# A change to a kernel

A Trainium2 kernel in Tile. Each change is traced through the code before it is run; then its result is given, and at the end why.

## The inputs

From the reference program:

~~~python
D_MODEL = 1024
BATCH = 1
SEQ = 512
DEPTH = 2
CHUNK = 64
N_EVEN = (DEPTH + 1) // 2
N_ODD = DEPTH // 2
A_WIDTH = D_MODEL // 2
A_KEY = 128
A_HEADS = A_WIDTH // A_KEY
A_VAL = A_WIDTH // A_HEADS
B_WIDTH = D_MODEL // 2
B_HEAD = 64
B_HEADS = B_WIDTH // B_HEAD
B_DECAY_LORA = 32
B_AAA_LORA = 32
B_GATE_LORA = 96
B_SHIFT_COLS = 3 * B_WIDTH + B_DECAY_LORA + B_AAA_LORA + B_GATE_LORA
EVEN_IN = 4 * A_WIDTH + B_SHIFT_COLS
C_WIDTH = D_MODEL // 4
C_GROUP = 16
C_GROUPS = C_WIDTH // C_GROUP
C_STATE = 64
D_WIDTH = D_MODEL - C_WIDTH
D_HEADS = 4
D_HEAD = D_WIDTH // D_HEADS
D_CONV = 4
ODD_IN = C_WIDTH + 4 * D_WIDTH + 2 * D_HEADS
FFN_HIDDEN = ((8 * D_MODEL // 3 + 255) // 256) * 256
RMS_EPS = 1e-6
GN_EPS = 64e-5
M_INIT = -1e30
F32 = jnp.float32
kernel_name = "hybrid_hgrn2_rwkv7_s5_mlstm_trunk"
_first_inputs = setup_inputs
_narrow_inputs = setup_inputs
~~~

The reference program's inputs, by name, type and shape:

~~~text
x: float32 [1, 512, 1024]
norm_mix: float32 [2, 1024]
norm_ffn: float32 [2, 1024]
norm_final: float32 [1024]
w_in_even: float32 [1, 1024, 3744]
w_out_even: float32 [1, 1024, 1024]
lb_table: float32 [3, 512]
a_norm: float32 [1, 512]
b_mu: float32 [1, 1696]
b_w0: float32 [1, 512]
b_w2: float32 [1, 32, 512]
b_a0: float32 [1, 512]
b_a2: float32 [1, 32, 512]
b_g2: float32 [1, 96, 512]
b_kk: float32 [1, 512]
b_ka: float32 [1, 512]
b_rk: float32 [1, 512]
b_ln_w: float32 [1, 512]
b_ln_b: float32 [1, 512]
w_in_odd: float32 [1, 1024, 3336]
w_out_odd: float32 [1, 1024, 1024]
c_lam_re: float32 [1, 16, 64]
c_lam_im: float32 [1, 16, 64]
c_log_step: float32 [1, 16]
c_b_re: float32 [1, 16, 64, 16]
c_b_im: float32 [1, 16, 64, 16]
c_c_re: float32 [1, 16, 16, 64]
c_c_im: float32 [1, 16, 16, 64]
c_d: float32 [1, 256]
c_glu_w: float32 [1, 256, 256]
c_glu_b: float32 [1, 256]
d_conv_q: float32 [1, 4, 768]
d_conv_k: float32 [1, 4, 768]
d_i_bias: float32 [1, 4]
d_f_bias: float32 [1, 4]
d_norm: float32 [1, 768]
ffn_gate: float32 [2, 1024, 2816]
ffn_up: float32 [2, 1024, 2816]
ffn_down: float32 [2, 2816, 1024]
~~~

## The kernel

This version passes the check below. Parts that the changes do not touch are left out, as marked.

~~~python
import math
from contextlib import ExitStack
import numpy as np
import concourse.bass as bass
import concourse.tile as tile
from concourse import mybir
from concourse._compat import with_exitstack
F32 = mybir.dt.float32
F32R = mybir.dt.float32r
U32 = mybir.dt.uint32
AF = mybir.ActivationFunctionType
ALU = mybir.AluOpType
ADD, SUB, MUL, MAX, MIN = ALU.add, ALU.subtract, ALU.mult, ALU.max, ALU.min
P = 128
SEQ = 512
DM = 1024
KD = DM // P
HID = 2816
KH = HID // P
RMS_EPS = 1e-6
GN_EPS = 64e-5
HALF = (slice(0, 64), slice(64, 128))
KAPPA = math.exp(-0.5)
_PSPEC = [
    ("g_mix0", 8), ("g_ffn0", 8), ("g_mix1", 8), ("g_ffn1", 8), ("g_fin", 8),
    ("lb0", 4), ("lb1", 4), ("lb2", 4), ("a_norm", 4),
    ("mu_r", 4), ("mu_k", 4), ("mu_v", 4), ("mu_l0", 1), ("mu_l1", 1),
    ("w0", 4), ("a0", 4), ("kk", 4), ("ka", 4), ("rk", 4), ("ln_w", 4), ("ln_b", 4),
    ("c_d", 2), ("glu_b", 2),
    ("cq", 24), ("ck", 24), ("d_norm", 6), ("gate_b", 1),
]
PCOL = {}
_n = 0
for _name, _w in _PSPEC:
    PCOL[_name] = _n
    _n += _w
NPAR = _n
C_ID = 0
C_M7 = 128
C_BO = C_M7 + 6 * 128
C_MST = C_BO + 128
C_I2 = C_MST + 128
NCON = C_I2 + 64
C2_SEL = 0
C2_NEG = 128
NCON2 = 256
def _constants():
    c = np.zeros((P, NCON), np.float32)
    c[:, C_ID:C_ID + P] = np.eye(P)
    s = np.arange(P)[:, None]
    t = np.arange(P)[None, :]
    c[:, C_M7:C_M7 + P] = (s == t) | ((s % 2 == 0) & (t == s + 1))
    for l, n in enumerate((32, 16, 8, 4, 2)):
        m = (s // (2 * n) == t // (2 * n)) & (s % (2 * n) < n) & (t % (2 * n) >= n)
        c[:, C_M7 + (l + 1) * P:C_M7 + (l + 2) * P] = m
    c[:, C_BO:C_BO + P] = s // 64 == t // 64
    tt = np.arange(64)[None, :]
    c[:, C_MST:C_MST + 64] = (s % 64) < tt
    c[:, C_MST + 64:C_MST + 128] = (s % 64) <= tt
    c[:, C_I2:C_I2 + 64] = (s % 64) == tt
    c2 = np.zeros((P, NCON2), np.float32)
    for h in range(4):
        c2[h, C2_SEL + (64, 0, 96, 32)[h]] = 1.0
    c2[:, C2_NEG:] = np.where(s > t, -1e30, 0.0)
    return c, c2
def _mlstm_perm():
    p = []
    for h in range(4):
        p += list(range(h * 192, h * 192 + 128))
    for h in range(4):
        p += list(range(h * 192 + 128, h * 192 + 192))
    return np.array(p)
def _cols(w, cols):
    a = w[:, cols]
    k, n = a.shape
    a = a.reshape(k // P, P, n // P, P)
    return np.ascontiguousarray(a.transpose(2, 1, 0, 3).reshape(n // P, P, k))
def _rows(w, cols, per):
    a = w[:, cols]
    k, n = a.shape
    a = a.reshape(k // (P * per), per, P, n)
    return np.ascontiguousarray(a.transpose(0, 2, 1, 3).reshape(k // (P * per), P, per * n))
def _layout(i):
# ... lines 84 to 87 left out
    def put(name, v):
        v = v.reshape(-1, P).T
        par[:, PCOL[name]:PCOL[name] + v.shape[1]] = v
# ... lines 91 to 109 left out
    o["par"] = par
    o["con"], o["con2"] = _constants()
    we = i["w_in_even"][0]
    b0 = 2048
# ... lines 114 to 148 left out
    o["wS"] = _cols(wo, 2560 + pm)
    g = np.zeros((DM, P), np.float32)
    g[:, 0:4] = wo[:, 3328:3332]
    g[:, 32:36] = wo[:, 3332:3336]
    o["wG"] = _cols(g, np.arange(P))
    w1 = i["w_out_odd"][0]
    w1 = w1[np.r_[np.arange(256), 256 + pm]].reshape(KD, P, DM)
    o["wO1a"] = _cols(w1[[0, 1, 2, 3, 6]].reshape(-1, DM), np.arange(DM))
    o["wO1b"] = np.ascontiguousarray(_cols(w1[[4, 5, 7]].reshape(-1, DM), np.arange(DM)).reshape(4, 2, P, 384)
                                     .transpose(0, 2, 1, 3).reshape(4, P, 768))
    def gp(a):
        return a.reshape(8, 2 * 64, *a.shape[2:])
    s5 = np.zeros((P, 24 + 4 * 128), np.float32)
    s5[:, 0:8] = gp(i["c_lam_re"][0]).T
    s5[:, 8:16] = gp(i["c_lam_im"][0]).T
    s5[:, 16:24] = np.repeat(i["c_log_step"][0].reshape(8, 2), 64, axis=1).T
    for j, n in enumerate(("c_b_re", "c_b_im")):
        s5[:, 24 + j * 128:24 + (j + 1) * 128] = gp(i[n][0]).transpose(1, 0, 2).reshape(P, 128)
    for j, n in enumerate(("c_c_re", "c_c_im")):
        a = i[n][0].transpose(0, 2, 1)
        s5[:, 280 + j * 128:280 + (j + 1) * 128] = gp(a).transpose(1, 0, 2).reshape(P, 128)
    o["s5"] = s5
    o["glu"] = _cols(i["c_glu_w"][0], np.arange(256)).transpose(1, 0, 2).reshape(P, 512).copy()
    return o
PRM = {'a': 2, 'b': 14, 'c': (0, 1, 2, 3), 'seq': ['L', 'P0', 'P1', 'H0', 'P2', 'P3', 'H1', 'H2', 'H3'], 'm': {}, 'prog': [[('F', 'P1')], [('rwp', 0, 0), ('F', 'H0')], [('inv', 0, 0), ('rwp', 0, 1)], [('inv', 0, 1), ('rwd', 0, 0), ('F', 'P3')], [('rwd', 0, 1), ('rwp', 1, 0), ('F', 'H1')], [('inv', 1, 0), ('rwp', 1, 1), ('F', 'H2')], [('inv', 1, 1), ('rwd', 1, 0), ('F', 'H3')]], 'e': 0.3, 'k': 10.0, 'hb': (0, 1, 2, 3), 'ha': (0, 1, 2, 3), 'hk': (0, 1, 2, 3), 'dq': 'gggg'}
@with_exitstack
def trunk(ctx: ExitStack, tc: tile.TileContext, A, out, dbg=None, start=0):
    nc = tc.nc
    V, S, G, T = nc.vector, nc.scalar, nc.gpsimd, nc.tensor
    PS = bass.MemoryType.PSUM
    def tap(name, ap):
        if dbg is not None and name in dbg:
            nc.sync.dma_start(dbg[name], ap)
    class Pools:
        def __init__(self):
            self.st = ExitStack()
        def pool(self, name, bufs=1, **kw):
            return self.st.enter_context(tc.tile_pool(name=name, bufs=bufs, **kw))
        def close(self):
            self.st.close()
    WP = 256
    const = ctx.enter_context(tc.tile_pool(name="const", bufs=1))
    whl = ctx.enter_context(tc.tile_pool(name="whl", bufs=2 * 1024 // WP))
    psd = ctx.enter_context(tc.tile_pool(name="psd", bufs=2, space=PS))
    ps0 = ExitStack()
    psm = [ps0.enter_context(tc.tile_pool(name="psm", bufs=3, space=PS))]
    psr = ps0.enter_context(tc.tile_pool(name="psr", bufs=3, space=PS))
    dram = ctx.enter_context(tc.tile_pool(name="dram", bufs=1, space=bass.MemoryType.DRAM))
    NOSYNC = mybir.DependencyInfo(mybir.DependencyClass.NoSync, mybir.DependencyReason.DATA)
    SETS = {AF.Exp: "natural_log_exp_and_others", AF.Ln: "natural_log_exp_and_others",
# ... lines 199 to 201 left out
    def act(o, i, f, bias=0.0, scale=1.0):
        want = SETS.get(f)
        if want is not None and want != epoch["set"]:
            ld = S.preload_act_table_set(want)
            for u in epoch["users"]:
                tc.add_manual_dep(ld.ins, u, NOSYNC, reason="table")
            epoch.update(set=want, load=ld.ins.name, users=[])
        a = S.activation(o, i, f, bias=bias, scale=scale)
        if want is not None:
            tc.add_manual_dep(a.ins, epoch["load"], NOSYNC, reason="table")
            epoch["users"].append(a.ins.name)
    def sigmoid(o, x, nbias=0.0):
        act(o, x, AF.Exp, bias=nbias, scale=-1.0)
        act(o, o, AF.Ln, bias=1.0)
        act(o, o, AF.Exp, scale=-1.0)
    def newton(r_, v, t):
        act(t, r_, AF.Square)
        V.scalar_tensor_tensor(t, v, -0.5, t, MUL, MUL)
        V.scalar_tensor_tensor(r_, t, 1.5, r_, ADD, MUL)
    def mm(o, w, a, start=True, stop=True):
        T.matmul(o, w, a, start=start, stop=stop)
    def mtile(name="m"):
        return psm[-1].tile([P, SEQ], F32, tag="m", name=name)
    def rtile(name="r"):
        return psr.tile([P, SEQ], F32, tag="r", name=name)
    def dtile():
        return psd.tile([P, SEQ], F32, tag="d", name="d")
    def bc(ap, n):
        return ap.unsqueeze(1).to_broadcast([ap.shape[0], n, ap.shape[1]])
    order = []
    if start < 1:
        for s in PRM["seq"]:
            nm, a, b = {"L": ("wB", 0, 2), "P": ("wB", 2, 3), "H": ("wA", 0, 4)}[s[0]]
            a += b * int(s[1:] or 0)
# ... lines 236 to 248 left out
    def onpool(unit, part):
        return PRM["a"] <= unit < PRM["b"] and part in PRM["c"]
    ready = []
    wlast = []
    pos = [0, 0]
    AHEAD = 1
    def wissue():
        nm, u, c0, n = order[pos[1]]
        raw = whl.tile([P, 1024], F32, tag="raw", name="raw", bufs=2)
# ... lines 258 to 262 left out
        for c in range(0, n, WP):
# ... lines 264 to 266 left out
            else:
                hi = whl.tile([P, WP], F32R, tag="hi", name="hi")
                lo = whl.tile([P, WP], F32R, tag="lo", name="lo")
# ... lines 270 to 273 left out
    def wget(nm):
        assert order[pos[0]][0] == nm, (nm, order[pos[0]])
        while pos[1] <= pos[0] + AHEAD and pos[1] < len(order):
            wissue()
        pos[0] += 1
        return ready[pos[0] - 1]
    def split(h, l, src, eng=V):
        S.copy(h, src)
        eng.tensor_tensor(l, src, h.bitcast(F32), SUB)
    def mm3(ps, wh, wl, ah, al, first, last):
        mm(ps, wh, ah, first, False)
        mm(ps, wh, al, False, False)
        mm(ps, wl, ah, False, last)
    later = []
    early = [0]
    def defer(f):
        later.append(f)
        early[0] = PRM.get("d", 2)
    def flush():
        while later:
            later.pop(0)()
# ... lines 295 to 307 left out
    def run(gen, until=None):
        while True:
            try:
                if next(gen) == until and until is not None:
                    return None
            except StopIteration as e:
                return e.value
    def proj(nm, hh, hl):
        return run(projg(nm, hh, hl))
    def weave(*streams):
        live = [[0.0, j, g, m] for j, (g, m) in enumerate(streams)]
        while live:
            e = min(live, key=lambda t: t[:2])
            v = next(e[2], None)
            if v is None or v == e[3]:
                live.remove(e)
            elif not isinstance(v, str):
                e[0] += v
    def scaled(gen, f):
        for v in gen:
            yield v * f
    def beside(*gens):
        gens = list(gens)
        n = len(gens)
        while gens:
            for g in list(gens):
                v = next(g, None)
                if v is None:
                    gens.remove(g)
                else:
                    yield v / n
    class Norm:
        def __init__(self, pool, gname, hh, hl, rstd, eng):
            self.pool, self.g, self.hh, self.hl, self.rstd, self.eng = pool, gname, hh, hl, rstd, eng
            self.n = 0
        def step(self, k, x):
            pool = self.pool
            if self.hh is not None:
                act(self.hh[:, k, :], x, AF.Copy, scale=pc(self.g, k))
                V.scalar_tensor_tensor(self.hl[:, k, :], x, pc(self.g, k), self.hh[:, k, :].bitcast(F32), MUL, SUB)
            if not self.n:
                act(self.rstd, x, AF.Square)
            else:
                sq = pool.tile([P, SEQ], F32, tag="sq", name="sq", bufs=2)
                act(sq, x, AF.Square)
                self.eng.tensor_tensor(self.rstd, self.rstd, sq, ADD)
            self.n += 1
        def stats(self):
            ps = mtile()
            mm(ps, ones, self.rstd)
            v, t = (self.pool.tile([P, SEQ], F32, tag="sq", name="sq", bufs=2) for _ in range(2))
            V.tensor_scalar(v, ps, 1.0 / DM, RMS_EPS, MUL, ADD)
            act(self.rstd, v, AF.Ln)
            act(self.rstd, self.rstd, AF.Exp, scale=-0.5)
            newton(self.rstd, v, t)
    con = const.tile([P, NCON], F32, name="con")
    par = const.tile([P, NPAR], F32, name="par")
    def pc(name, j=0):
        c = PCOL[name] + j
        return par[:, c:c + 1]
    nc.sync.dma_start(par, A["par"])
    S.preload_act_table_set("natural_log_exp_and_others")
    ident = con[:, C_ID:C_ID + P]
    blk1 = con[:, C_BO:C_BO + P]
    id2 = con[:, C_I2:C_I2 + 64]
    ones = const.tile([P, P], F32, name="ones")
    V.memset(ones, 1.0)
    rst64 = const.tile([P, SEQ], F32, name="rst64")
    V.memset(rst64, 1.0)
    V.memset(rst64.rearrange("p (c t) -> p c t", t=64)[:, :, 0:1], 0.0)
    cb = const.tile([P, 8], F32, name="cb")
    for j, v in enumerate((RMS_EPS, GN_EPS, 10.0 * math.log(2.0), math.pi / 2)):
        V.memset(cb[:, j:j + 1], v)
    B_RMS, B_GN, B_KK, B_PI2 = (cb[:, j:j + 1] for j in range(4))
    ph = ctx.enter_context(tc.tile_pool(name="h", bufs=1, side="right"))
    def htiles():
        return (ph.tile([P, KD, SEQ], F32R, tag="hh", name="hh"), ph.tile([P, KD, SEQ], F32R, tag="hl", name="hl"),
                ph.tile([P, SEQ], F32, tag="rstd", name="rstd"))
    def xtiles(st, src):
        px = st.pool("x", side="right")
        x = [px.tile([P, SEQ], F32, name=f"x{k}") for k in range(KD)]
        for k in range(KD):
            nc.scalar.dma_start(x[k], src[k])
        return x
    def halves(f):
        for h in range(2):
            f(HALF[h], slice(64 * h, 64 * h + 64))
    scr_wt = dram.tile([P, 2, 8, P], F32, name="scr_wt")
    scr_cl = dram.tile([P, 2, 8, 9, 16], F32, name="scr_cl")
    scr_k = dram.tile([32, 8, 240], F32, name="scr_k")
    scr_lam = dram.tile([P, 2, 6, 8], F32, name="scr_lam")
    def s5_setup(p5):
        sp = p5.tile([P, 24 + 512], F32, name="sp")
        nc.sync.dma_start(sp, A["s5"])
        yield 0
        sm = p5.tile([P, 24, 8], F32, name="sm")
# ... lines 404 to 424 left out
        pwr = p5.tile([P, 8, 9], F32, name="pwr")
        pwi = p5.tile([P, 8, 9], F32, name="pwi")
# ... lines 427 to 435 left out
        ct = [p5.tile([P, 2 * 9 * 16], F32, name=f"ct{j}") for j in range(2)]
# ... lines 437 to 459 left out
        for a, n in ((1, 1), (2, 2), (4, 4)):
            shp = [P, 8, n]
            cmul(V, pwr[:, :, a + 1:a + 1 + n], pwi[:, :, a + 1:a + 1 + n],
                 pwr[:, :, 1:1 + n], pwi[:, :, 1:1 + n],
                 pwr[:, :, a:a + 1].to_broadcast(shp), pwi[:, :, a:a + 1].to_broadcast(shp), shp)
        yield 0
        lam = p5.tile([P, 2, 6, 8], F32, name="lam")
# ... lines 467 to 474 left out
        bbr = p5.tile([P, 8, 16], F32, name="bbr")
        bbi = p5.tile([P, 8, 16], F32, name="bbi")
        shp = [P, 8, 16]
        cmul(V, bbr, bbi, cfr.unsqueeze(2).to_broadcast(shp), cfi.unsqueeze(2).to_broadcast(shp), bre, bim, shp)
        for b in range(4):
            q = slice(2 * b, 2 * b + 2)
            wd = p5.tile([P, 2, 2, 8, 16], F32, tag="wd", name="wd")
            cl = p5.tile([P, 2, 2, 9, 16], F32, tag="cl", name="cl")
            for o, n, m_r, m_i in ((wd, 8, bbr, bbi), (cl, 9, cre, cim)):
                yield 0
                shp = [P, 2, n, 16]
                cmul(G, o[:, 0], o[:, 1], pwr[:, q, 0:n].unsqueeze(3).to_broadcast(shp),
                     pwi[:, q, 0:n].unsqueeze(3).to_broadcast(shp), m_r[:, q].unsqueeze(2).to_broadcast(shp),
                     m_i[:, q].unsqueeze(2).to_broadcast(shp), shp)
            G.tensor_scalar(cl[:, 1], cl[:, 1], -1.0, None, MUL)
            bbd = p5.tile([P, 2, 2, 32], F32, tag="bbd", name="bbd")
# ... lines 491 to 495 left out
            kks = p5.tile([32, 2, 240], F32, tag="kks", name="kks")
# ... lines 497 to 504 left out
            wt = p5.tile([P, 2, 2, P], F32, tag="wt", name="wt")
# ... lines 506 to 515 left out
    def layer0():
# ... lines 517 to 523 left out
        for k in range(KD):
            xk = px.tile([P, SEQ], F32, name=f"x{k}")
            nc.sync.dma_start(xk, A["xT"][:, k, :])
            x.append(xk)
            if k in (0, KD - 1):
                wissue()
        nc.sync.dma_start(con, A["con"])
        lora = pu.tile([P, 1024], F32, name="lora")
        nc.sync.dma_start(lora, A["lora"])
        for k in range(KD):
            nrm.step(k, x[k])
        defer(nrm.stats)
        lbt = pu.tile([P, 8, 4], F32, name="lbt")
        t0, t1, t2 = (par[:, PCOL[f"lb{j}"]:PCOL[f"lb{j}"] + 4] for j in range(3))
        V.tensor_tensor(lbt[:, 0, :], t0, t1, MAX)
        V.tensor_tensor(lbt[:, 0, :], lbt[:, 0, :], t2, MAX)
        for j, l in enumerate((t0, t1, t2)):
            V.tensor_tensor(lbt[:, 1 + j, :], l, lbt[:, 0, :], SUB)
        act(lbt[:, 1:4, :], lbt[:, 1:4, :], AF.Exp)
        V.tensor_tensor(lbt[:, 4, :], lbt[:, 1, :], lbt[:, 2, :], ADD)
        V.tensor_tensor(lbt[:, 4, :], lbt[:, 4, :], lbt[:, 3, :], ADD)
        V.reciprocal(lbt[:, 5, :], lbt[:, 4, :])
        V.tensor_tensor(lbt[:, 6, :], lbt[:, 1, :], lbt[:, 5, :], MUL)
        V.tensor_scalar(lbt[:, 7, :], lbt[:, 6, :], -1.0, 1.0, MUL, ADD)
        nwa = pu.tile([P, 8], F32, name="nwa")
        V.tensor_scalar(nwa, par[:, PCOL["w0"]:PCOL["w0"] + 8], -1.0, None, MUL)
        oka = pu.tile([P, 4], F32, name="oka")
        V.tensor_scalar(oka, par[:, PCOL["ka"]:PCOL["ka"] + 4], -1.0, 1.0, MUL, ADD)
        omu = pu.tile([P, 14], F32, name="omu")
        V.tensor_scalar(omu, par[:, PCOL["mu_r"]:PCOL["mu_r"] + 14], -1.0, 1.0, MUL, ADD)
        scr_ya = dram.tile([4, P, SEQ], F32, name="scr_ya")
        scr_yb = dram.tile([2, P, SEQ], F32, name="scr_yb")
        scr_a = dram.tile([2, 2, 2, 2, 2, 4, 32, 32], F32, name="scr_a")
        scr_u = dram.tile([2, 2, 2, 2, 2, 4, 32, 32], F32, name="scr_u")
        M7 = con[:, C_M7:C_M7 + 6 * P].bitcast(U32).rearrange("p (l t) -> p l t", t=P)
        mst = con[:, C_MST:C_MST + 64]
        min_ = con[:, C_MST + 64:C_MST + 128]
        mboth = con[:, C_MST:C_MST + 128]
        N2 = 256
        praw = l0.pool("raw")
        sl = Pools()
        pl = sl.pool("rw")
        def ring(name):
            return pa.tile([P, SEQ], F32, tag="ring", name=name, bufs=5)
        def pair(t, n):
            v = t.rearrange("p (b h t) -> p b h t", h=2, t=n)
            return v[:, :, 0, :], v[:, :, 1, :]
        def hgrn(h):
            us = []
            for j in range(4):
                ps = yield from projg("wA", hh, hl)
                u = ring("vf") if j == 3 else pa.tile([P, SEQ], F32, tag=f"u{j}", name=f"u{j}")
                V.tensor_tensor(u, ps, rstd, MUL)
                us.append(u)
            f, q, sg, vf = us
            pt = mtile()
            for b in range(4):
                t = slice(b * P, (b + 1) * P)
                T.transpose(pt[:, t], vf[:, t], ident)
            vt = pa.tile([P, SEQ], F32, tag="vt", name="vt")
            S.copy(vt, pt)
            yield 0.5
            lb, lb1 = lbt[:, 6, h:h + 1], lbt[:, 7, h:h + 1]
            s1 = ring("s1")
            s2 = ring("s2")
            for d, u in ((f, f), (s1, q), (s2, sg)):
                sigmoid(d, u)
            V.tensor_scalar(f, f, lb1, lb, MUL, ADD)
            V.tensor_tensor(q, q, s1, MUL)
            V.tensor_tensor(sg, sg, s2, MUL)
            k = pa.tile([P, SEQ], F32, tag="k", name="k", bufs=1)
            V.tensor_scalar(k, f, -1.0, 1.0, MUL, ADD)
            act(f, f, AF.Ln)
            c = pa.tile([P, SEQ], F32, tag="c", name="c", bufs=1)
            V.tensor_tensor_scan(c, rst64, f, 0.0, MUL, ADD)
            att = pa.tile([P, SEQ], F32, tag="att", name="att", bufs=1)
            a3 = att.rearrange("p (b t) -> p b t", t=P)
            e0 = ring("e0")
            e1 = ring("e1")
            f0, f1 = pair(f, 1)
            act(pair(e0, 1)[1], f1, AF.Exp, scale=-1.0)
            act(pair(e1, 1)[1], f1, AF.Exp)
            yield 0
            for e, s in ((e0, k), (e1, q)):
                V.tensor_tensor(pair(e, 1)[1], pair(e, 1)[1], pair(s, 1)[1], MUL)
                V.tensor_copy(pair(e, 1)[0], pair(s, 1)[0])
            for l, n in enumerate((1, 32, 16, 8, 4, 2)):
                pp = mtile()
                if n > 1:
                    e = ring("e")
                    ea, eb = pair(e, n)
                    ca, cb_ = pair(c, n)
                    mid = ca[:, :, n - 1:n].to_broadcast([P, SEQ // (2 * n), n])
                    (V if h in PRM["hb"] else G).tensor_tensor(eb, cb_, mid, SUB)
                    (V if h in PRM["ha"] else G).tensor_tensor(ea, mid, ca, SUB)
                    act(e, e, AF.Exp)
                    V.tensor_tensor(eb, eb, pair(q, n)[1], MUL)
                    V.tensor_tensor(ea, ea, pair(k, n)[0], MUL)
                    m = 64 // n
                    for b in range(4):
                        mm(pp[:, b * 64:(b + 1) * 64], e[:, b * P:(b + 1) * P], eb[:, b * m:(b + 1) * m, :])
                    o, u = (a.rearrange("p (b j h t) -> p b j h t", j=m, h=2, t=n)[:, :, :, 1, :] for a in (att, M7[:, l, :]))
                    V.copy_predicated(o, u.to_broadcast([P, 4, m, n]),
                                      pp[:, 0:256].rearrange("p (b j t) -> p b j t", j=m, t=n))
                else:
                    for b in range(4):
                        t = slice(b * P, (b + 1) * P)
                        mm(pp[:, t], e0[:, t], e1[:, t])
                    V.tensor_tensor(a3, pp.rearrange("p (b t) -> p b t", t=P), bc(con[:, C_M7:C_M7 + P], 4), MUL)
                yield 1.0
            c3 = c.rearrange("p (c t) -> p c t", t=64)
            ec = ring("ec")
            act(ec, c, AF.Exp)
            V.tensor_tensor(q, q, ec, MUL)
            kd = ring("kd")
            (V if h in PRM["hk"] else G).tensor_tensor(kd.rearrange("p (c t) -> p c t", t=64), c3[:, :, 63:64].to_broadcast([P, 8, 64]), c3, SUB)
            act(kd, kd, AF.Exp)
            V.tensor_tensor(kd, kd, k, MUL)
            kt = ring("kt")
            pt = mtile()
            for b in range(4):
                t = slice(b * P, (b + 1) * P)
                T.transpose(pt[:, t], kd[:, t], ident)
            S.copy(kt, pt)
            kv = [mtile(), mtile()]
            yield 0.5
            for i in range(7):
# ... lines 651 to 653 left out
            st = pa.tile([P, 7, P], F32, tag="st", name="st")
# ... lines 655 to 660 left out
            for b in range(4):
                t = slice(b * P, (b + 1) * P)
                mm(po[:, t], vt[:, t], att[:, t], True, False)
                for i in (2 * b, 2 * b + 1):
                    if i > 0:
# ... lines 666 to 684 left out
        def zeroed(name, shape):
            t = pl.tile(shape, F32, tag=name, name=name)
            G.memset(t, 0.0)
            return t
# ... lines 689 to 695 left out
        hst = [pl.tile([P, P], F32, name=f"hs{j}") for j in range(2)]
        def rset(j):
            return dict(ar=pl.tile([P, 4, 2, 64], F32, name=f"ar{j}"),
                        pb=pl.tile([P, 4, 2, 64], F32, name=f"pb{j}"),
                        kr=pl.tile([P, 4, 2, 64], F32, name=f"kr{j}"),
                        y=pl.tile([P, 4, 2, 64], F32, name=f"y{j}"),
                        vbd=zeroed(f"vbd{j}", [P, 4, P]),
                        am=pl.tile([P, 4, 32], F32, name=f"am{j}"),
                        bon=pl.tile([P, N2], F32, name=f"bon{j}"),
                        dc=pl.tile([P, 4], F32, name=f"dc{j}"))
        sets = [rset(j) for j in range(4)]
        which = {(g, p): sets[2 * (p % 2) + g] for g in range(2) for p in range(4)}
        def c4(t):
            return t.rearrange("p (c t) -> p c t", t=64)
        def t2(name):
            return pl.tile([P, N2], F32, tag="t", name=name, bufs=PRM.get("t", 7))
        sg_t = {}
        def rw_gates(q, g):
            hs = slice(g * N2, (g + 1) * N2)
            ps, pa_ = rtile(), rtile()
            for j in range(2):
                p = 2 * q + j
                c = slice(j * N2, (j + 1) * N2)
                mm(ps[:, c], lora[96:128, p * P:(p + 1) * P], la0[96:128, hs])
                mm(pa_[:, c], lora[0:32, 512 + p * P:512 + (p + 1) * P], la1[0:32, hs])
                s = pl.tile([P, N2], F32, tag="s", name="s", bufs=2)
                a = pl.tile([P, N2], F32, tag="a", name="a", bufs=2)
                sigmoid(s, ps[:, c], nwa[:, p:p + 1])
                sigmoid(a, pa_[:, c], nwa[:, 4 + p:5 + p])
                sg_t[g, p] = (s, a)
            yield 2.0
        def dq(j):
            return {"s": nc.sync, "g": G, "a": S}[PRM["dq"][j]]
        def rw_prep(g, p):
            hs = slice(g * N2, (g + 1) * N2)
            k, r, v = (t[:, hs] for t in rkv[p])
            s, a = sg_t[g, p]
            R = which[g, p]
            ar, pb, kr, y, vbd = (R[n] for n in ("ar", "pb", "kr", "y", "vbd"))
            bb, kb, ak = bbs[p % 2], kbs[p % 2], aks[p % 2]
            c = t2("c")
            V.tensor_tensor_scan(c, rst64[:, 0:N2], s, 0.0, MUL, ADD)
            V.tensor_tensor(s, c, s, SUB)
            er, ea, ek = t2("er"), t2("ea"), t2("ek")
            act(er, c, AF.Exp, scale=-KAPPA)
            act(ea, s, AF.Exp, scale=-KAPPA)
            act(ek, c, AF.Exp, scale=KAPPA)
            V.tensor_copy(R["dc"].unsqueeze(2), c4(er)[:, :, 63:64])
            yield 2.0
            sq = c
            act(sq, k, AF.Square, scale=pc("kk", p))
            ps = rtile()
            mm(ps[:, 0:N2], blk1, sq)
            rn = t2("rn")
            V.tensor_scalar(rn, ps[:, 0:N2], 1e-24, None, MAX)
            act(sq, rn, AF.Ln, scale=float(2 ** 20))
            act(sq, sq, AF.Exp, scale=-0.5, bias=B_KK)
            newton(sq, rn, R["bon"])
            yield 2.0
            V.scalar_tensor_tensor(rn, k, pc("kk", p), sq, MUL, MUL)
            V.tensor_tensor(ar[:, :, 0, :], c4(rn), c4(ea), MUL)
            V.tensor_tensor(ar[:, :, 1, :], c4(r), c4(er), MUL)
            V.scalar_tensor_tensor(rn, rn, -1.0, a, MUL, MUL)
            V.tensor_scalar(a, a, pc("ka", p), oka[:, p:p + 1], MUL, ADD)
            V.tensor_tensor(a, a, k, MUL)
            halves(lambda rw, cs: V.tensor_tensor(bb[rw, :, cs], c4(rn)[rw], c4(ek)[rw], MUL))
            halves(lambda rw, cs: V.tensor_tensor(kb[rw, :, cs], c4(a)[rw], c4(ek)[rw], MUL))
            yield 3.0
            V.scalar_tensor_tensor(sq, r, pc("rk", p), a, MUL, MUL)
            mm(ps[:, N2:], blk1, sq)
            V.tensor_tensor(R["bon"], ps[:, N2:], v, MUL)
            yield 1.0
            ps = rtile()
# ... lines 769 to 779 left out
            for h in range(2):
                for b in range(2):
                    q = 64 * h + 32 * b
                    dq(0).dma_start(scr_a[p // 2, g, p % 2, h, b].rearrange("c s t -> s c t"),
                                      pb[q:q + 32, :, 0, 32 * b:32 * b + 32])
            V.tensor_copy(R["am"], pb[:, :, 0, 32:64])
# ... lines 786 to 804 left out
            for i in range(4):
                mm(ps[:, i * 64:(i + 1) * 64], ak[:, i, :], vc[:, i * 64:(i + 1) * 64])
            S.copy(y[:, :, 1, :], c4(ps[:, 0:N2]))
        def rw_inverse(q, g):
            iu = pl.tile([32, 32, 32], F32, tag="iu", name="iu")
            dq(1).dma_start(iu, scr_a[q, g].rearrange("p h b c s t -> (p h b c) s t"))
            G.memset(iu.rearrange("p a b -> p (a b)")[:, 0:1024:33], 1.0)
            for j in range(1, 31):
                n = 31 - j
                t3 = pl.tile([32, N2], F32, tag="ti", name="ti")[:, 0:j * n].rearrange("p (a b) -> p a b", b=n)
                G.tensor_tensor(t3, iu[:, j:j + 1, j + 1:].to_broadcast([32, j, n]),
                                iu[:, 0:j, j:j + 1].to_broadcast([32, j, n]), MUL)
                G.tensor_tensor(iu[:, 0:j, j + 1:], iu[:, 0:j, j + 1:], t3, ADD)
                yield 1.2
            dq(2).dma_start(scr_u[q, g].rearrange("p h b c s t -> (p h b c) s t"), iu)
        def rw_solve(g, p):
            R = which[g, p]
            ar, pb, y = (R[n] for n in ("ar", "pb", "y"))
            ub, am, wu = ubs[p % 2], ams[0], wus[p % 2]
            for h in range(2):
                for b in range(2):
                    q = 64 * h + 32 * b
                    dq(3).dma_start(ub[q:q + 32, :, q:q + 32], scr_u[p // 2, g, p % 2, h, b].rearrange("c s t -> s c t"))
                V.tensor_copy(am[64 * h:64 * h + 32, :, 64 * h + 32:64 * h + 64], R["am"][64 * h:64 * h + 32])
            yf = y.rearrange("p c a t -> p c (a t)")
            z = pl.tile([P, 4, P], F32, tag="z", name="z")
            yield 2.0
            ps = rtile()
            for i in range(4):
                mm(ps[:, i * P:(i + 1) * P], ub[:, i, :], yf[:, i, :])
            S.copy(z.rearrange("p c t -> p (c t)"), ps)
            yield 1.5
            ps = rtile()
            for i in range(4):
                mm(ps[:, i * P:(i + 1) * P], am[:, i, :], z[:, i, :])
            V.tensor_tensor(z.rearrange("p c t -> p (c t)"), yf.rearrange("p c t -> p (c t)"), ps, ADD)
            yield 1.5
            ps = rtile()
            for i in range(4):
                mm(ps[:, i * P:(i + 1) * P], ub[:, i, :], z[:, i, :])
            p4 = ps.rearrange("p (c a t) -> p c a t", a=2, t=64)
            S.copy(wu[HALF[0], :, :, 0:64], p4[HALF[0]])
            V.tensor_copy(wu[HALF[1], :, :, 64:128], p4[HALF[1]])
            yield 1.5
            ps = rtile()
            for i in range(4):
                mm(ps[:, i * P:(i + 1) * P], wu[:, i, 0, :], pb[:, i].rearrange("p a t -> p (a t)"))
            mr = ar.rearrange("p c a t -> p c (a t)")
            V.tensor_tensor(mr.rearrange("p c t -> p (c t)"), mr.rearrange("p c t -> p (c t)"), ps, ADD)
            yield 1.0
        def rw_chain(g, p):
            hs = slice(g * N2, (g + 1) * N2)
            R = which[g, p]
            ar, pb, kr, vbd, dc = (R[n] for n in ("ar", "pb", "kr", "vbd", "dc"))
            mr = ar.rearrange("p c a t -> p c (a t)")
            wu, sb, hb = wus[p % 2], sbs[p % 2], hst[p % 2]
            py_ = rtile()
            for c in range(4):
# ... lines 863 to 866 left out
                if not first:
                    mm(o, hb, mr[:, c, :], False, True)
                if not (g == 1 and c == 3):
                    S.copy(sb[HALF[0], 0:64], o[HALF[0], 0:64])
# ... lines 871 to 874 left out
                    yield 1.0
                    V.tensor_scalar(hb, pt[:, 0:P], dc[:, c:c + 1], None, MUL)
                yield 1.5
            ys, sq = (kr.rearrange("p c a t -> p (c a t)")[:, j * N2:(j + 1) * N2] for j in range(2))
            S.copy(c4(ys), py_.rearrange("p (c a t) -> p c a t", a=2, t=64)[:, :, 1, :])
            yield 1.0
            pm = rtile()
            mm(pm[:, 0:N2], blk1, ys)
            V.scalar_tensor_tensor(ys, pm[:, 0:N2], -1.0 / 64, ys, MUL, ADD)
            act(sq, ys, AF.Square)
            yield 1.5
            mm(pm[:, N2:], blk1, sq)
            v, tmp = (R["y"].rearrange("p c a t -> p (c a t)")[:, j * N2:(j + 1) * N2] for j in range(2))
            V.tensor_scalar(v, pm[:, N2:], 1.0 / 64, GN_EPS, MUL, ADD)
            act(sq, v, AF.Ln)
            act(sq, sq, AF.Exp, scale=-0.5)
# ... lines 891 to 895 left out
            pg = rtile()
            mm(pg[:, 0:N2], lora[0:96, p * P:(p + 1) * P], la0[0:96, hs])
            V.tensor_tensor(R["bon"], ys, pg[:, 0:N2], MUL)
            tap(f"yb{p}_{g}", R["bon"])
            if p < 2:
                nc.sync.dma_start(scr_yb[p][:, hs], R["bon"])
        def shifted(ps, j, dst):
            ur = pu.tile([P, SEQ + 1], F32, tag="ur", name="ur")
            V.memset(ur[:, 0:1], 0.0)
            V.tensor_tensor(ur[:, 1:], ps, rstd, MUL)
            act(dst, ur[:, 1:], AF.Copy, scale=omu[:, j:j + 1])
            V.scalar_tensor_tensor(dst, ur[:, :SEQ], pc("mu_r", j), dst, MUL, ADD)
        la0 = pu.tile([P, SEQ], F32, tag="la0", name="la0")
        la1 = pu.tile([P, SEQ], F32, tag="la1", name="la1")
        rkv = [None] * 4
        yhl = [None] * 8
        def rw_proj(p):
            rkv[p] = []
            for j, m in enumerate((4, 0, 8)):
                ps = yield from projg("wB", hh, hl)
                u = praw.tile([P, SEQ], F32, tag=f"raw{p % 2}{j}", name=f"raw{p}{j}")
                shifted(ps, m + p, u)
                rkv[p].append(u)
        def rw_lora():
            ps = yield from projg("wB", hh, hl)
            shifted(ps, 12, la0)
            act(la0[0:96], la0[0:96], AF.Sigmoid)
            act(la0[96:128], la0[96:128], AF.Tanh)
            ps = yield from projg("wB", hh, hl)
            shifted(ps, 13, la1)
        def dense():
            for s in PRM["seq"]:
                yield from {"L": rw_lora, "P": rw_proj, "H": hgrn}[s[0]](*map(int, s[1:]))
                yield s
        def rwp(q, g):
            yield from rw_gates(q, g)
            yield from beside(rw_prep(g, 2 * q), rw_prep(g, 2 * q + 1))
        def rwd(q, g):
            yield from rw_solve(g, 2 * q)
            yield from rw_solve(g, 2 * q + 1)
            yield from beside(rw_chain(g, 2 * q), rw_chain(g, 2 * q + 1))
        F = dense()
        run(F, "L")
        sx.close()
        sa = Pools()
        pa = sa.pool("hg", side="right")
        kinds = dict(rwp=rwp, rwd=rwd, inv=rw_inverse, gates=rw_gates, prep=rw_prep, solve=rw_solve, chain=rw_chain)
        def build(s):
            if s[0] == "then":
                for c in s[1:]:
                    yield from build(c)
            elif s[0] == "beside":
                yield from beside(*(build(c) for c in s[1:]))
            else:
                yield from scaled(kinds[s[0]](*s[1:]), PRM["m"].get(s[0], 1.0))
        for stage in PRM["prog"]:
            weave(*((F, s[1]) if s[0] == "F" else (build(s), None) for s in stage))
        sa.close()
# ... lines 954 to 956 left out
        py = sy.pool("yy", side="right")
        free = [(praw, f"raw{j}{i}") for j in range(2) for i in range(3)] + [(pu, "ur"), (pu, "la1")]
        free += [(pl, f"{t}{j}") for t in ("bb", "kb") for j in range(2)] + [(py, f"yy{j}") for j in range(4)]
        def ytile():
            pool, tag = free.pop(0)
            return pool.tile([P, SEQ], F32R, tag=tag, name="ysp")
        def outa():
            for k in (0, 1, 2, 4, 5, 3):
                yhl[k] = (ytile(), ytile())
                raw = pl.tile([P, SEQ], F32, tag=f"ak{k % 2}", name="yraw")
# ... lines 967 to 969 left out
            for n in range(KD):
                w = wget("wO0a")
                ps = dtile()
                for j, k in enumerate((0, 1, 2, 4, 5)):
                    mm3(ps, *w[j], *yhl[k], j == 0, j == 4)
                    yield 0.7
                V.tensor_tensor(x[n], x[n], ps, ADD)
        weave((scaled(rwd(1, 1), PRM.get("e", 1.0)), None), (outa(), "end"))
        for k in (6, 7):
            yhl[k] = (ytile(), ytile())
            for g in range(2):
                hs = slice(g * N2, (g + 1) * N2)
                split(yhl[k][0][:, hs], yhl[k][1][:, hs], which[g, k - 4]["bon"])
        sl.close()
        l0.close()
        return x, so, sy, yhl
    def ffn(l, x, hh, hl, rstd, pf, on_ready, side=()):
# ... lines 987 to 989 left out
        for n in range(KH):
            pg = proj(f"wGU{l}", hh, hl)
            g1 = pf.tile([P, SEQ], F32, tag="g1", name="g1", bufs=2)
# ... lines 993 to 997 left out
            ah.append(pf.tile([P, SEQ], F32R, name=f"ah{n}"))
            al.append(pf.tile([P, SEQ], F32R, name=f"al{n}"))
# ... lines 1000 to 1018 left out
    scr_x = dram.tile([KD, P, SEQ], F32, name="scr_x")
    if start < 1:
# ... lines 1021 to 1025 left out
        for u in range(4):
            w = wget("wO0b")
            for i in range(2):
                n = 2 * u + i
                ps = dtile()
                for j, k in enumerate((3, 6, 7)):
                    mm3(ps, *w[3 * i + j], *yhl[k], j == 0, j == 2)
                V.tensor_tensor(x[n], x[n], ps, ADD)
# ... lines 1034 to 1037 left out
        psm.append(ctx.enter_context(tc.tile_pool(name="psn", bufs=6, space=PS)))
# ... lines 1039 to 1043 left out
        def ready0(n):
            if not box:
                box.extend(htiles())
                box.append(Norm(pn, "g_mix1", *box, G))
            box[3].step(n, x[n])
            nc.scalar.dma_start(scr_x[n], x[n])
            tap(f"x2_{n}", x[n])
# ... lines 1051 to 1055 left out
    else:
        nc.scalar.dma_start(con, A["con"])
        sx = Pools()
        run(s5_setup(sx.pool("s5t")))
# ... lines 1060 to 1067 left out
    scr_c = dram.tile([2, 8, 16, 8, 64], F32, name="scr_c")
    scr_y = dram.tile([16, 16, 8, 64], F32, name="scr_y")
    ALL = slice(0, P)
    ROW = (64, 0, 96, 32)
    HD = 1.0 / math.sqrt(192.0)
    s1 = Pools()
    p1 = s1.pool("u1")
    yc = [p1.tile([P, SEQ], F32, name=f"yc{n}") for n in range(2)]
    smq = Pools()
    pq = smq.pool("mq")
    con2 = pq.tile([P, NCON2], F32, name="con2")
    nc.scalar.dma_start(con2, A["con2"])
    neg = con2[:, C2_NEG:C2_NEG + P]
    vt1 = pq.tile([P, 4, SEQ], F32, name="vt1")
    vt2 = pq.tile([P, 4, 4, P], F32, name="vt2")
# ... lines 1083 to 1085 left out
    qt = [pq.tile([P, SEQ], F32, tag=f"qt{n}", name=f"qt{n}") for n in range(6)]
    ka = [pq.tile([P, SEQ], F32, tag=f"ka{n}", name=f"ka{n}") for n in range(4)]
    kb_ = [pq.tile([P, SEQ], F32, tag=f"kb{n}", name=f"kb{n}") for n in range(4)]
    for h in range(4):
        G.memset(kb_[h][HALF[1 - h % 2]], 0.0)
    so = [pq.tile([P, SEQ], F32, name=f"so{n}") for n in range(6)]
    emx = pq.tile([P, SEQ], F32, name="emx")
    nmx = pq.tile([P, SEQ], F32, name="nmx")
    agc = pq.tile([P, 40], F32, name="agc")
    gates_u = []
    def conv(ps, name, n, dst, urgent):
        ur = pcv.tile([P, SEQ + 3], F32, tag="ur", name="ur", bufs=2)
        V.memset(ur[:, 0:3], 0.0)
        V.tensor_tensor(ur[:, 3:], ps, rstd, MUL)
        t = pcv.tile([P, SEQ], F32, tag="ct", name="ct", bufs=2)
# ... lines 1101 to 1106 left out
        else:
            sg = pcv.tile([P, SEQ], F32, tag="cs", name="cs")
# ... lines 1109 to 1111 left out
    def qk(g):
        for n in (2 * g, 4 + g, 2 * g + 1):
            ps = yield from projg("wQ", hh, hl)
            conv(ps, "cq", n, [(ALL, qt[n])], g == 0)
            ps = yield from projg("wK", hh, hl)
            if n < 4:
                dst = [(ALL, ka[n])]
            else:
                dst = [(HALF[j], kb_[2 * (n - 4) + j]) for j in range(2)]
            conv(ps, "ck", n, dst, g == 0)
    def ogate(g):
        for n in (2 * g, 4 + g, 2 * g + 1):
            ps = yield from projg("wS", hh, hl)
            V.tensor_tensor(so[n], ps, rstd, MUL)
            if g == 0:
                act(so[n], so[n], AF.Tanh, scale=0.5)
                V.tensor_scalar(so[n], so[n], 0.5, 0.5, MUL, ADD)
            else:
                sigmoid(so[n], so[n])
    def values():
        for n in range(6):
            ps = yield from projg("wV", hh, hl)
            vf = pcv.tile([P, SEQ], F32, tag="ct", name="vf", bufs=2)
# ... lines 1135 to 1146 left out
    def dense1():
# ... lines 1148 to 1151 left out
        gt = prow.tile([36, SEQ], F32, name="gt")
# ... lines 1153 to 1162 left out
    def s5():
        for n in range(2):
            ur = p5.tile([P, 8, 64], F32, tag="ur", name="ur")
# ... lines 1166 to 1168 left out
        lam = p5.tile([P, 2, 6, 8], F32, name="lam")
        wt = p5.tile([P, 2, 8, P], F32, name="wt")
        cl = p5.tile([P, 2, 8, 9, 16], F32, name="cl")
        tz = p5.tile([P, 8, 2, P], F32, name="tz")
        glu = p5.tile([P, SEQ], F32, name="glu")
# ... lines 1174 to 1178 left out
        ub5 = p5.tile([P, 16, 64], F32, name="ub5")
# ... lines 1180 to 1182 left out
        hst5 = p5.tile([P, 2, 8, 65], F32, name="hst5")
# ... lines 1184 to 1191 left out
        yg = p5.tile([P, 16, 64], F32, name="yg")
# ... lines 1193 to 1198 left out
        ks = [p5.tile([P, 8, 64], F32, name=f"ks{j}") for j in range(3)]
        ks.append(p5.tile([P, 8, 64], F32, tag="ur", name="ks3"))
        for k in range(6):
            d = 1 << k
            n = 64 - d
            shp = [P, 8, n]
            lr, li = (lam[:, q, k, :].unsqueeze(2).to_broadcast(shp) for q in range(2))
            sr_, si_ = (hst5[:, q, :, 1:1 + n] for q in range(2))
            dr_, di_ = (hst5[:, q, :, 1 + d:] for q in range(2))
# ... lines 1208 to 1215 left out
            V.tensor_tensor(dr_, dr_, t0, ADD)
            yield PRM.get("k", 6.0)
        for h in range(2):
            ps = mtile()
# ... lines 1220 to 1230 left out
        for n in range(2):
            ys = p5.tile([P, 8, 64], F32, tag="ur", name="ys5")
# ... lines 1233 to 1254 left out
    hglu = p1.tile([P, 2], F32, name="hglu")
    V.tensor_scalar(hglu, par[:, PCOL["glu_b"]:PCOL["glu_b"] + 2], 0.5, None, MUL)
    AGI = {}
    def gates():
        gt = gates_u[0]
        V.tensor_scalar(gt, gt, par[0:36, PCOL["gate_b"]:PCOL["gate_b"] + 1], None, ADD)
        fr = prow.tile([4, SEQ], F32, name="fr")
        V.tensor_copy(fr, gt[32:36])
        ir = gt[0:4]
        ra, rb_, rc, ml, fc = (prow.tile([4, SEQ], F32, name=f"r{j}") for j in range(5))
# ... lines 1265 to 1279 left out
        ag = prow.tile([4, 10, P], F32, name="ag")
        V.tensor_tensor(rb_, ir, fc, SUB)
        me = prow.tile([4, 4], F32, name="me")
# ... lines 1283 to 1311 left out
    def attention(g):
        na = {}
        nb = pat.tile([P, SEQ], F32, tag="nb", name="nb")
        for h in (2 * g, 2 * g + 1):
# ... lines 1316 to 1320 left out
            for j in range(4):
# ... lines 1322 to 1325 left out
                w = pat.tile([P, n], F32, tag=f"w{j}", name="w", bufs=2)
# ... lines 1327 to 1337 left out
            na[h] = pat.tile([P, SEQ], F32, tag="na", name="na", bufs=2)
# ... lines 1339 to 1347 left out
        rd = pat.tile([P, SEQ], F32, tag="rd", name="rd")
# ... lines 1349 to 1358 left out
        sqb = pat.tile([P, SEQ], F32, tag="sqb", name="sqb")
        act(sqb, nb, AF.Square)
        for h in (2 * g, 2 * g + 1):
            rw = HALF[h % 2]
            sqa = pat.tile([P, SEQ], F32, tag="sqa", name="sqa", bufs=2)
# ... lines 1364 to 1368 left out
            rs = pat.tile([P, SEQ], F32, tag="rs", name="rs", bufs=2)
            v = pat.tile([P, SEQ], F32, tag="v", name="v")
# ... lines 1371 to 1380 left out
        for n, t in ((2 * g, na[2 * g]), (2 * g + 1, na[2 * g + 1]), (4 + g, nb)):
            tap(f"yd{n}", t)
            h_, l_ = (pq.tile([P, SEQ], F32R, tag=free.pop(0), name="ysp") for _ in range(2))
# ... lines 1384 to 1390 left out
    F = dense1()
# ... lines 1392 to 1397 left out
    p5 = s5p.pool("s5", side="right")
    weave((scaled(gates(), PRM.get("i", 1.0)), None), (scaled(s5(), PRM.get("j", 1.0)), None), (F, "0"))
    s5p.close()
    srow.close()
# ... lines 1402 to 1405 left out
    dt = pat.tile([P, SEQ], F32, name="dt")
    G.memset(dt, 1.0)
    weave((scaled(attention(0), PRM.get("f", 1.0)), None), (F, "1"))
    scv.close()
    syc = Pools()
    pyc = syc.pool("ychl")
    LO, HI = (0, 1, 2, 3, 6), (4, 5, 7)
    def outa1():
        yield from F
        for n in range(2):
            h_ = pyc.tile([P, SEQ], F32R, name=f"ych{n}")
            l_ = pyc.tile([P, SEQ], F32R, name=f"ycl{n}")
            split(h_, l_, yc[n])
            acts[n] = (h_, l_)
        for n in range(KD):
            w = wget("wO1a")
            ps = dtile()
            for j, k in enumerate(LO):
                mm3(ps, *w[j], *acts[k], j == 0, j == 4)
                yield 0.7
            V.tensor_tensor(x[n], x[n], ps, ADD)
    weave((scaled(attention(1), PRM.get("h", 1.0)), None), (outa1(), "end"))
    sat.close()
    syc.close()
# ... lines 1430 to 1433 left out
    for u in range(4):
        w = wget("wO1b")
        for i in range(2):
            n = 2 * u + i
            ps = dtile()
            for j, k in enumerate(HI):
                mm3(ps, *w[3 * i + j], *acts[k], j == 0, j == 2)
            V.tensor_tensor(x[n], x[n], ps, ADD)
# ... lines 1442 to 1447 left out
    ssq = pn.tile([P, SEQ], F32, name="ssq")
    def final(n, t=None):
        if t is None:
            sq = ssq if n == 0 else pn.tile([P, SEQ], F32, tag="sq", name="sq", bufs=2)
# ... lines 1452 to 1457 left out
        sq, r_, v = (pn.tile([P, 256], F32, tag=f"f{j}", name="f", bufs=2) for j in range(3))
# ... lines 1459 to 1478 left out
INS = ["xT", "par", "con", "con2", "wA", "wB", "lora", "wO0a", "wO0b", "wGU0", "wD0", "wGU1", "wD1",
       "wC", "wQ", "wK", "wV", "wS", "wG", "wO1a", "wO1b", "s5", "glu"]
def kernel(**inputs):
# ... lines 1482 to 1485 left out
    A = {}
    arrays = {}
    for n in INS:
        a = np.ascontiguousarray(lay[n])
        arrays[f"in_{n}_dram"] = a
        A[n] = nc.dram_tensor(f"in_{n}_dram", a.shape, mybir.dt.from_np(a.dtype), kind="ExternalInput").ap()
    out = nc.dram_tensor("out_0_dram", (KD, P, SEQ), F32, kind="ExternalOutput").ap()
# ... lines 1493 to 1498 left out
~~~

## The check

Each version is built for the chip and then run in the instruction-level simulator with its race detector on. The run must end, and the outputs must be finite and agree with the reference within bounds. A version can fail by a data race, a semaphore race, a deadlock, NaN or inf, wrong values, a read of memory that it has not written, or a refusal by the build. The simulator fills memory that was never written with NaN and refuses most reads of bytes that still belong to an earlier tile. Tile gives a tile its slot at its first write; tiles of one tag take their slots in the order in which the code first writes them, while other ready work may be reordered; a deadlock over slots is found when the kernel is built. The race detector takes semaphore waits and drains, with what follows from them, as order. Queue order serves between TensorE's matmuls and transposes, except in the row-tile case below; on another engine it does not order a compute instruction's write after an earlier compute instruction's read, whatever the distance. It also counts as data races, when nothing orders them, two engines on one PSUM bank and 32-partition quadrant, reads included; two matmuls from different row tiles of one tiling mode into one bank and quadrant; and two Pool instructions in which different Q7 cores both read or both write the same 16 partitions, the cores being counted from each operand's start partition. A wait on an engine's compute instruction covers its earlier compute instructions. Most reads of SBUF or PSUM bytes last written under another tensor's name are refused, padding included.

## Change 1, to the kernel above

~~~diff
--- before.py
+++ after.py
@@ -170,7 +170,7 @@
     o["s5"] = s5
     o["glu"] = _cols(i["c_glu_w"][0], np.arange(256)).transpose(1, 0, 2).reshape(P, 512).copy()
     return o
-PRM = {'a': 2, 'b': 14, 'c': (0, 1, 2, 3), 'seq': ['L', 'P0', 'P1', 'H0', 'P2', 'P3', 'H1', 'H2', 'H3'], 'm': {}, 'prog': [[('F', 'P1')], [('rwp', 0, 0), ('F', 'H0')], [('inv', 0, 0), ('rwp', 0, 1)], [('inv', 0, 1), ('rwd', 0, 0), ('F', 'P3')], [('rwd', 0, 1), ('rwp', 1, 0), ('F', 'H1')], [('inv', 1, 0), ('rwp', 1, 1), ('F', 'H2')], [('inv', 1, 1), ('rwd', 1, 0), ('F', 'H3')]], 'e': 0.3, 'k': 10.0, 'hb': (0, 1, 2, 3), 'ha': (0, 1, 2, 3), 'hk': (0, 1, 2, 3), 'dq': 'gggg'}
+PRM = {'a': 2, 'b': 14, 'c': (0, 1, 2, 3), 'seq': ['L', 'P0', 'P1', 'H0', 'P2', 'P3', 'H1', 'H2', 'H3'], 'm': {}, 'prog': [[('F', 'P1')], [('rwp', 0, 0), ('F', 'H0')], [('inv', 0, 0), ('rwp', 0, 1)], [('inv', 0, 1), ('then', ('beside', ('solve', 0, 0), ('solve', 0, 1)), ('beside', ('chain', 0, 0), ('chain', 0, 1))), ('F', 'P3')], [('then', ('beside', ('solve', 1, 0), ('solve', 1, 1)), ('beside', ('chain', 1, 0), ('chain', 1, 1))), ('rwp', 1, 0), ('F', 'H1')], [('inv', 1, 0), ('rwp', 1, 1), ('F', 'H2')], [('inv', 1, 1), ('then', ('beside', ('solve', 0, 2), ('solve', 0, 3)), ('beside', ('chain', 0, 2), ('chain', 0, 3))), ('F', 'H3')]], 'e': 0.3, 'k': 10.0, 'hb': (0, 1, 2, 3), 'ha': (0, 1, 2, 3), 'hk': (0, 1, 2, 3), 'dq': 'gggg'}
 @with_exitstack
 def trunk(ctx: ExitStack, tc: tile.TileContext, A, out, dbg=None, start=0):
     nc = tc.nc
~~~

### Trace

1. The diff has one hunk, the `PRM` line.
   - Stage 4: `('rwd', 0, 0)` becomes `then(beside(solve 0 0, solve 0 1), beside(chain 0 0, chain 0 1))`.
   - Stage 5: `('rwd', 0, 1)` becomes the same form with solves and chains (1,0), (1,1).
   - Stage 7: `('rwd', 1, 0)` becomes the same form with (0,2), (0,3).
   - Touched through `rw_solve`: `ubs`, `ams[0]`, `wus`, pool `pl` tag `z`, PSUM pool `psr` tag `r`. The other `PRM` keys are the same.

2. Are the index pairs right? `rwd(q, g)` calls `rw_solve(g, 2 * q)`, `rw_solve(g, 2 * q + 1)`, then the chains beside each other. `rwd(0,0)` gives (0,0),(0,1); `rwd(0,1)` gives (1,0),(1,1); `rwd(1,0)` gives (0,2),(0,3). The new tuples match argument order `(g, p)`. The untouched tail `rwd(1, 1)` still covers (1,2),(1,3). The mapping closes.

3. Does the builder accept the new words? `build` has `"then"` and `"beside"` branches, and `kinds` has `solve` and `chain`. `beside` yields `v / n`, a float, since `scaled` yields `v * f`; `weave` adds it. Stage 4 is therefore a working stream. The chains start only after the `beside` of the solves is exhausted.

4. What changed in order: previously solve p ran to its end before solve p+1. Now `beside` takes one `next` from each in turn. Stage 4 by hand, solve p=0 called X and p=1 called Y:
   - Round 1: X fills `ub` = `ubs[0]`, writes `am`, calls `pl.tile(... tag="z")` (z0, unwritten). Y fills `ubs[1]`, writes `am`, calls for z1.
   - Round 2: X takes rtile A, multiplies, `S.copy(z..., ps)` first writes z0. Y takes rtile B, multiplies, copies: first write of z1.
   - Round 3: X takes rtile C, `mm(..., am[:, i, :], z[:, i, :])`, then `V.tensor_tensor(z...)`. Y takes rtile D and does the same on z1.
   - Round 4: X takes rtile E, `mm(..., ub[:, i, :], z[:, i, :])`, the last read of z0. Y takes rtile F.
   - Round 5: `wu` against `pb` through two more rtiles.

5. Are the per-pair buffers separate? `ub` is `ubs[p % 2]` and `wu` is `wus[p % 2]`, so 0 and 1 are distinct; `R` sets are `2 * (p % 2) + g`, also distinct. `am` is `ams[0]` for both. In round 1 X copies its `R["am"]` blocks and Y then copies over the same blocks, before X's round 3 matmul. X's matmul, traced after Y's write, depends on Y's data. Pair 0 would get the wrong off-diagonal block: finite but wrong, if the program ran.

6. How many slots does z have? `pl = sl.pool("rw")` takes `bufs=1`, and `pl.tile([P, 4, P], F32, tag="z", name="z")` names no `bufs`. One slot. z1's first write, Y's round 2 `S.copy`, needs z0 released, and the release waits on all accessors of z0, the last being E's matmuls in round 4.

7. Can the scheduler defer Y's copy and run X on ahead? It may reorder ready work, so C's matmuls and X's vector add can pass the blocked copy: A frees after z0's copy, B stays held, C fits in the third of `psr`'s `bufs=3` slots. That part does not block.

8. Can E then be written? E carries tag `r` like D, and tiles of one tag are first written in code order. D comes before E: Y's round 3 runs before X's round 4. D's first write is the matmul that reads z1. Thus E waits for D, D waits for z1's copy, the copy waits for z0's release, and the release waits for E. The cycle contains no free choice. Free PSUM slots do not break it, since the hold is on order within the tag.

9. Could rtiles of other generators alter this? In stage 4 the companions are `inv`, which takes no rtile, and dense stream `P3`; whatever `projg` (left out) takes, extra rtiles between D and E would only add waits and would not reverse D before E. Stages 5 and 7 repeat the same pattern.

10. Do the chains add a fault? They are paired exactly as `rwd` paired them, on `sbs[p % 2]` and `hst[p % 2]`; part of `rw_chain` is left out, but its pairing is as before.

11. Weighing: two faults follow from the interleaved solves. The `ams[0]` overwrite would give wrong values in simulation. The single `z` slot with the ordered tag `r` forms a cycle that the build finds before any value is computed. The forecast is a deadlock over slots, in the first paired solve of stage 4; wrong values would rank next.

Verdict before the run: it deadlocks (chance of passing: 2 in 100).

### Result

The version deadlocked.

~~~text
DeadlockException: Deadlock detected!
Tile yraw_4027 (needed by I-4028, InstDMACopy from kernel.py::967) is waiting for a slot of tag 'ak0' of pool 'rw' (bufs=1); all of that tag's slots are held by ak0_233.
Tile z_1559 (needed by I-1589, InstTensorCopy from kernel.py::835) is waiting for a slot of tag 'z' (without tag= or offset=, a tile's tag is its name) of pool 'rw' (bufs=1); all of that tag's slots are held by z_1527.
Tile yraw_4033 (needed by I-4034, InstDMACopy from kernel.py::967) is waiting for a slot of tag 'ak1' of pool 'rw' (bufs=1); all of that tag's slots are held by ak1_235.
Tile raw_4303 (needed by I-4304, InstDMACopy from kernel.py::258) is waiting for a slot of tag 'raw' (without tag= or offset=, a tile's tag is its name) of pool 'whl' (bufs=2); all of that tag's slots are held by raw_4136, raw_4226.
Tile hi_4146 (needed by I-4148, InstTensorCopy from kernel.py::281) is waiting for a slot of tag 'hi' (without tag= or offset=, a tile's tag is its name) of pool 'whl' (bufs=8); all of that tag's slots are held by hi_3691, hi_3695, hi_3699, hi_4063, hi_4067, hi_4071, hi_4138, hi_4142.
If the tiles on a line above must be live at the same time, raise bufs= for their tag or give some of them another tag.
  line 1493, in kernel: with tile.TileContext(nc) as tc:
~~~

## Trying a fix

Step 8 found this cycle: `z_1559`, needed by I-1589, is the second solve's z, and `z_1527`, holding the only `z` slot, is the first's. Ending z's life at the `am` matmuls breaks it without more SBUF; step 5's shared `ams[0]` needs a later copy too.

~~~diff
--- before.py
+++ after.py
@@ -826,5 +826,4 @@
                     q = 64 * h + 32 * b
                     dq(3).dma_start(ub[q:q + 32, :, q:q + 32], scr_u[p // 2, g, p % 2, h, b].rearrange("c s t -> s c t"))
-                V.tensor_copy(am[64 * h:64 * h + 32, :, 64 * h + 32:64 * h + 64], R["am"][64 * h:64 * h + 32])
             yf = y.rearrange("p c a t -> p c (a t)")
             z = pl.tile([P, 4, P], F32, tag="z", name="z")
@@ -835,12 +834,14 @@
             S.copy(z.rearrange("p c t -> p (c t)"), ps)
             yield 1.5
+            for h in range(2):
+                V.tensor_copy(am[64 * h:64 * h + 32, :, 64 * h + 32:64 * h + 64], R["am"][64 * h:64 * h + 32])
             ps = rtile()
             for i in range(4):
                 mm(ps[:, i * P:(i + 1) * P], am[:, i, :], z[:, i, :])
-            V.tensor_tensor(z.rearrange("p c t -> p (c t)"), yf.rearrange("p c t -> p (c t)"), ps, ADD)
+            V.tensor_tensor(yf.rearrange("p c t -> p (c t)"), yf.rearrange("p c t -> p (c t)"), ps, ADD)
             yield 1.5
             ps = rtile()
             for i in range(4):
-                mm(ps[:, i * P:(i + 1) * P], ub[:, i, :], z[:, i, :])
+                mm(ps[:, i * P:(i + 1) * P], ub[:, i, :], yf[:, i, :])
             p4 = ps.rearrange("p (c a t) -> p c a t", a=2, t=64)
             S.copy(wu[HALF[0], :, :, 0:64], p4[HALF[0]])
~~~

The first z is released by C's matmuls, and C precedes D in tag `r`, so the second copy can proceed. The sum goes into `y`, which the printed chain uses afterwards only as scratch. Each `am` copy now sits beside its matmuls with no yield between. No tile is added. The remaining risk is the chains of stage 5, which now start earlier beside `rw_prep` and share three `psr` slots; their printed tiles release without needing later ones. Chance of passing: 86 in 100.

The patched version passed the check.

The run confirms that the patched version builds and passes with the solves still interleaved; it was not run on a chip. The patch cures the fault for the check. The two solves are not independent: with one `z` slot and one `ams[0]`, the second solve's copies into them wait for the first solve's `am` products. The moved `am` copy was not tested alone, so its need is argued from the code. The forecast's `y` claim covers printed lines only. Its claim that the chains' printed tiles need no later ones is not supported for `py_`: that tile is still read after the loop, and in the loop `hb` is written from `pt`, whose allocation is left out. That no cycle forms there rests on the run.

## Why change 1 failed

The rule is Tile's: tiles of one tag are first written in code order, and a slot passes on only after its holder's last access. The single slot comes from `pl = sl.pool("rw")`, whose `bufs` defaults to 1.

Before the change, `rwd` ran `rw_solve(g, 2 * q)` to its end before `rw_solve(g, 2 * q + 1)`. That kept the first solve's last read of `z` ahead of the second's copy, and the reads of `ams[0]` ahead of its refill.

On a chip. The build stops while the instructions are being ordered, so no program exists and nothing reaches a chip.

The trace in hindsight. The forecast was right. Step 8 decided it, with step 6 supplying the single slot; the message prints the same tag, pool and `bufs=1`. It does not print the order within tag `r`; that link is read from the code, and the patched run agrees with it. Recounted, steps 4, 6 and 7 hold: four `rtile()` calls per solve, three `psr` slots, one z slot.

Step 5 named a second fault, solve 1 overwriting `ams[0]` before solve 0's product. The code supports it, but no run shows it: the build stopped first, and the patched version has each `am` copy traced just before its own products. Steps 5, 9 and 10 touch left-out lines (the making of `ubs`, `ams` and `wus`, `projg`, part of `rw_chain`), but the verdict does not need them.

To carry over. When two generators that ran in sequence are interleaved, check every tile tag and shared buffer they use: a tag whose slots are all held closes a cycle when each holder's last access has to wait, through another tag's order or a data dependence, for the tile that still needs a slot. A shared buffer that one stream refills before the other stream's read gives that read the wrong data.
